# A change to a kernel

A Trainium2 kernel in raw Bass. Each change is traced through the code before it is run; then its result is given, and at the end why.

## The inputs

From the reference program:

~~~python
D_MODEL = 1024
BATCH = 1
SEQ = 1024
DEPTH = 1
D_MIX = D_MODEL
SB_HEAD_DIM = 64
D_SB = D_MIX // 2
SB_HEADS = D_SB // SB_HEAD_DIM
BLOCK_Q = 128
D_LRU = D_MIX // 4
LRU_BLOCKS = 4
LRU_BLOCK = D_LRU // LRU_BLOCKS
LRU_CONV_WIDTH = 4
LRU_C = 8.0
D_CONF = D_MIX // 4
CONF_CONV_WIDTH = 31
D_IN = 3 * D_SB + 2 * D_LRU + 2 * D_CONF
N_GROUPS = 4
EXPERTS_PER_GROUP = 8
N_EXPERTS = N_GROUPS * EXPERTS_PER_GROUP
TOP_K_FINE = 2
D_EXPERT = D_MODEL // 2
MOE_BLOCK = 256
EPS = 1e-6
DEPTH_2 = 2
GRID_W = 64
CTX_LEN = 256
DEEPNORM_ALPHA = (2 * DEPTH_2) ** 0.25
DEEPNORM_BETA = (8 * DEPTH_2) ** -0.25
LN_EPS = 1e-6
N_EVEN = (DEPTH_2 + 1) // 2
N_ODD = DEPTH_2 // 2
GLA_HEADS = 4
GLA_DK = 64
GLA_DV = 128
GLA_QK_W = GLA_HEADS * GLA_DK
GLA_V_W = GLA_HEADS * GLA_DV
GLA_GATE_RANK = 16
GLA_TAU = 16.0
GLA_CHUNK = 64
MLA_HEADS = 8
MLA_NOPE = 64
MLA_ROPE = 32
MLA_V = 64
MLA_Q_RANK = 256
MLA_KV_RANK = 128
MLA_V_W = MLA_HEADS * MLA_V
MLA_SCALE = (MLA_NOPE + MLA_ROPE) ** -0.5
def setup_inputs(seed=0):
    out = dict(first_inputs(seed))
    for name, value in second_inputs(seed + 1).items():
        if name != "x":
            out[name + "_2"] = value
    return out
def setup_inputs(seed=0):
    import zlib
    import numpy as np
    out = dict(_drawn_inputs(seed))
    spreads = {}
    factors = {'k_norm_g': 2.785,
     'lru_ba': 8.0,
     'lru_bx': 6.201,
     'conf_ln_b': 4.255,
     'conf_pw_b': 2.903,
     'ctx_2': 8.0,
     'c_ctx_2': 4.153,
     'ada_b_2': 5.148,
     'gla_b_2': 8.0,
     'gla_norm_g_2': 8.0,
     'mla_q_norm_g_2': 8.0,
     'mla_w_uq_2': 6.905,
     'mla_kv_norm_g_2': 8.0,
     'sgu_b_2': 4.841}
    for name, (base, spread) in spreads.items():
        noise = np.random.default_rng([zlib.crc32(name.encode()), seed]).standard_normal(out[name].shape)
        drawn = base * np.exp(spread * noise) if base else spread * noise
        out[name] = jnp.asarray(drawn.astype(out[name].dtype))
    for name, factor in factors.items():
        out[name] = (out[name] * factor).astype(out[name].dtype)
    return out
~~~

## The kernel

This version passes the check below. Parts that the changes do not touch are left out, as marked.

~~~python
from contextlib import ExitStack
import concourse.bass as bass
from concourse import mybir
F32 = mybir.dt.float32
F32R = mybir.dt.float32r
I32 = mybir.dt.int32
U32 = mybir.dt.uint32
ALU = mybir.AluOpType
ACT = mybir.ActivationFunctionType
AX = mybir.AxisListType.X
ADD, SUB, MUL, MAX, MIN = ALU.add, ALU.subtract, ALU.mult, ALU.max, ALU.min
EPS = 1e-6
# ... lines 13 to 16 left out
    def up(self, *key):
        self.n += self.step
        assert not Signal.settled or self.count[key] == self.n, (self.sem, key)
        self.count[key] = self.n
        return self.sem, self.step
    def at(self, *key):
        return self.sem, self.count[key] if Signal.settled else self.count.get(key, 0)
# ... lines 24 to 26 left out
    def up(self, *key):
        return self.base.up(self.stage, *key)
    def at(self, *key):
        return self.base.at(self.stage, *key)
# ... lines 31 to 42 left out
    def wait_ge(self, sem, value):
        if value > self.had.get(id(sem), 0):
            self.had[id(sem)] = value
            self.e.wait_ge(sem, value)
    def then(self, ins, sig, *key):
        ins.then_inc(*sig.up(*key))
        self.wait_ge(*sig.at(*key))
class Ring:
    def __init__(self, banks):
        self.banks, self.bank, self.before, self.empty = banks, {}, {}, {}
        self.start()
    def start(self):
        self.at, self.held = {}, {}
    def take(self, key, order):
        n = self.at.get(order, 0)
        self.at[order] = n + 1
        return self.take_bank(key, order[n % len(order)])
    def take_bank(self, key, b):
        self.bank[key] = b
        self.before[key] = self.held.get(b)
        self.held[b] = key
        return self.banks[b]
    def ps(self, *key):
        return self.banks[self.bank[key]]
    def emptied(self, *key):
        return self.empty.get(self.before[key], [])
    def frees(self, key, *counts):
        self.empty[key] = list(counts)
# ... lines 71 to 73 left out
T = 1024
NT = 8
D = 1024
# ... lines 77 to 90 left out
    same = (s // 64) == (t // 64)
# ... lines 92 to 122 left out
def build(nc, A, out):
    constants_at = {}
    at = 0
# ... lines 126 to 132 left out
    with ctx:
        MEM = ctx.enter_context(nc.sbuf_tensor("mem", [128, 401 * K4 // 2], F32))
        mem_at = nc.sbuf_base - 401 * K4 * 2
        CS = ctx.enter_context(nc.sbuf_tensor("cst", [128, NC - 256], F32))
        SM = ctx.enter_context(nc.sbuf_tensor("small", [128, 552], F32))
        PSM = ctx.enter_context(nc.psum_tensor("psm", [128, 8, 512], F32))
        PB = Ring([PSM[:, i, :] for i in range(8)])
# ... lines 140 to 146 left out
        def mem(kb, shape, p=128):
            n = 1
            for s in shape:
                n *= s
            o = round(kb * K4)
            ap = MEM[0:p, o:o + n]
            if len(shape) == 2:
                ap = ap.rearrange("p (a b) -> p a b", a=shape[0])
            if len(shape) == 3:
                ap = ap.rearrange("p (a b c) -> p a b c", a=shape[0], b=shape[1])
            return ap
# ... lines 158 to 163 left out
        def cst(name):
            o, n = constants_at[name]
            return CS[:, o:o + n]
# ... lines 167 to 172 left out
        def mm(p, o, l, r, start, stop):
            return p.e.matmul(o, l, r, start=start, stop=stop, skip_group_check=True)
# ... lines 175 to 179 left out
        def take(p, *key, order=ALL):
            ps = PB.take(key, order)
            for count in PB.emptied(*key):
                p.wait_ge(*count)
            return ps
        def take_bank(p, b, *key):
            ps = PB.take_bank(key, b)
            for count in PB.emptied(*key):
                p.wait_ge(*count)
            return ps
# ... lines 190 to 196 left out
        def rsqrt(p, o, src, n, s, *key):
            p.then(p.e.activation(o, src, ACT.Ln, scale=1.0 / n, bias=epsc[0:o.shape[0], 0:1]), s, "ln", *key)
            return p.e.activation(o, o, ACT.Exp, scale=-0.5)
        X = mem(0, [NT, D])
# ... lines 201 to 242 left out
            def frees(self, i, count):
                self.free[i] = count
# ... lines 245 to 263 left out
        slot_in = {kb: load(f"slot{kb}_in") for kb in (64, 72, 80, 88, 96, 104, 112, 128, 144, 147, 160)}
        def piece(kb, src, col, n=256):
# ... lines 266 to 276 left out
        mv = small(16)
        mvv = mv.rearrange("p (t k) -> p t k", k=2)
        rs8 = small(8)
        nb8 = small(8)
        sq8 = small(8)
        def bn_row(p, s, i, src, arrived=None):
# ... lines 283 to 287 left out
            p.e.bn_aggr(mvv[:, i, :], b).then_inc(*s.up("mv", i))
        class Turned:
# ... lines 290 to 310 left out
            def mean_square_vector(self, p, q=None):
                a, b = self.part(q)[0], self.part(q)[-1] + 1
                p.wait_ge(*self.dve.at("mv", b - 1))
                if not self.center:
                    p.then(p.e.tensor_tensor(sq8[:, a:b], mvv[:, a:b, 0], mvv[:, a:b, 0], MUL), self.dve, "sq", q)
                    p.e.tensor_tensor(sq8[:, a:b], sq8[:, a:b], mvv[:, a:b, 1], ADD).then_inc(*self.dve.up("ms", q))
            def stats_scalar(self, p, q=None):
                a, b = self.part(q)[0], self.part(q)[-1] + 1
                if not self.center:
                    p.wait_ge(*self.dve.at("ms", q))
                    src = sq8[:, a:b]
                else:
                    p.wait_ge(*self.dve.at("mv", b - 1))
                    src = mvv[:, a:b, 1]
                rsqrt(p, rs8[:, a:b], src, 1, self.act, "rs", q).then_inc(*self.act.up("rs", q))
            def center_vector(self, p, q=None):
                a, b = self.part(q)[0], self.part(q)[-1] + 1
                p.wait_ge(*self.act.at("rs", q))
                p.e.scalar_tensor_tensor(nb8[:, a:b], mvv[:, a:b, 0], -1.0, rs8[:, a:b], MUL, MUL).then_inc(*self.dve.up("nb", q))
            def norm_vector(self, p, q=None):
                if self.center:
                    p.wait_ge(*self.dve.at("nb", q))
                p.wait_ge(*self.act.at("rs", q))
# ... lines 334 to 340 left out
            def norm_scalar(self, p, q=None):
                if self.center:
                    p.wait_ge(*self.dve.at("nb", q))
                p.wait_ge(*self.act.at("rs", q))
# ... lines 345 to 402 left out
        XRP = mem(160, [2, 1027])
# ... lines 404 to 549 left out
        def qk_tail_tensor(p, k):
            ps = take(p, "qs", k, order=SB_ if k < 14 else LB_)
            p.wait_ge(*in_act.at("sq", k))
            mm(p, ps[:, :], cst("bd64"), sqb[k % 4], True, True).then_inc(*in_pe.up("qs", k))
        SPLIT_AT = {1: 5, 5: 6, 9: 7, 13: 8, 14: 9}
        def project_scalar(p, lru, conf):
# ... lines 556 to 578 left out
            for k, (e, half) in enumerate(QKT):
# ... lines 580 to 582 left out
                p.e.activation(sqb[k % 4], PB.ps("qk", k), ACT.Square).then_inc(*in_act.up("sq", k))
# ... lines 584 to 600 left out
        def qk_tail_scalar(p, k):
# ... lines 602 to 604 left out
            rsqrt(p, rb[k % 2], PB.ps("qs", k), 64, in_act, "r", k).then_inc(*in_act.up("r", k))
# ... lines 606 to 673 left out
        def lru_scalar(p):
# ... lines 675 to 680 left out
            for j in range(2):
                LT = XRP[:, j, 0:1024]
# ... lines 683 to 709 left out
                p.e.activation(LT, LT, ACT.Exp, scale=0.5).then_inc(*lru_act.up("root", j))
                for _ in range(4):
                    yield
        def lru_vector(p):
# ... lines 714 to 729 left out
            for j in range(2):
                LT = XRP[:, j, 0:1024]
                for _ in range(5):
                    yield
                for half in range(2):
                    s0 = slice(512 * half, 512 * half + 512)
                    p.wait_ge(*lru_act.at("2t", j, half))
                    p.e.tensor_tensor(LT[:, s0], LT[:, s0], LTM, SUB).then_inc(*lru_dve.up("one", j, half))
# ... lines 738 to 752 left out
        def conf_tensor(p):
# ... lines 754 to 760 left out
            for half in range(2):
                p.wait_ge(*conf_act.at("sq", half, 1))
# ... lines 763 to 765 left out
                s0 = slice(512 * half, 512 * half + 512)
                p.wait_ge(*conf_dve.at("silu", half, 1))
                p.wait_ge(*pw_in.at())
                for j in range(2):
                    cb = take(p, "cw", half, j, order=AZ)
                    mm(p, cb[:, :], pw[:, 0, 128 * j:128 * j + 128], CA[:, 0, s0], True, False)
                    mm(p, cb[:, :], pw[:, 1, 128 * j:128 * j + 128], CA[:, 1, s0], False, True).then_inc(*conf_pe.up("pw", half, j))
# ... lines 773 to 775 left out
        def conf_scalar(p):
            for _ in range(62):
                yield
            for half in range(2):
                s0 = slice(512 * half, 512 * half + 512)
                for j in range(2):
# ... lines 782 to 784 left out
                    p.e.activation(CQ[:, j, :], CA[:, j, s0], ACT.Square).then_inc(*conf_act.up("sq", half, j))
# ... lines 786 to 790 left out
                rsqrt(p, CR, PB.ps("cs", half), 256, conf_act, "r", half).then_inc(*conf_act.up("r", half))
                PB.frees(("cs", half), conf_act.at("ln", "r", half))
                for j in range(2):
                    p.wait_ge(*conf_dve.at("ln", half, j))
                    p.e.activation(CQ[:, j, :], CA[:, j, s0], ACT.Sigmoid).then_inc(*conf_act.up("e", half, j))
# ... lines 796 to 804 left out
        def conf_vector(p):
# ... lines 806 to 818 left out
            for half in range(2):
                s0 = slice(512 * half, 512 * half + 512)
# ... lines 821 to 826 left out
            for half in range(2):
                s0 = slice(512 * half, 512 * half + 512)
# ... lines 829 to 833 left out
                for j in range(2):
                    p.wait_ge(*conf_act.at("e", half, j))
                    p.e.tensor_tensor(CA[:, j, s0], CA[:, j, s0], CQ[:, j, :], MUL).then_inc(*conf_dve.up("silu", half, j))
# ... lines 837 to 858 left out
        wo_act, wo_dve, wo_pe = [Later(x, "wo") for x in (at_act, at_dve, at_pe)]
        def attention_sync(p):
# ... lines 861 to 864 left out
            for i in range(NT):
                if i == 6:
                    p.wait_ge(*wo_dve.at(1))
                p.e.dma_start(X[:, i, :], xs[:, i, :]).then_inc(*x_in[i].up("again"))
# ... lines 869 to 898 left out
                        out_sums_tensor(p, 0, t, take_bank(p, (7, 0)[t], "on", 0, t))
        def keys_tensor(p, s):
            hp, qt = ITEMS[s]
            n = 128 * qt + 128
            for c in range(1 + qt // 4):
# ... lines 904 to 907 left out
                for h in range(2):
                    q0 = 64 * h
# ... lines 910 to 957 left out
        def attention_scalar(p, conf):
# ... lines 959 to 961 left out
            p.e.activation(STEP[:, 383:384], cst("ident")[:, 127:128], ACT.Copy).then_inc(*at_act.up("step"))
# ... lines 963 to 1026 left out
        def left_vector(p, s):
# ... lines 1028 to 1031 left out
            for h in range(2):
                keep = KP[s % 3][:, h, 0:n][:, ::-1]
                p.e.tensor_tensor_scan(keep, keep, zero.broadcast_to([128, n]), 1.0, MUL, ADD).then_inc(*at_dve.up("left", s, h))
# ... lines 1035 to 1048 left out
        NSQ = [mem(kb, [512]) for kb in (TB, TB + 2, TB + 4, TB + 6, 144, 146, 148, 150)]
        NR = [mem(kb, [512]) for kb in (152, 154, 156, 158, 152, 154)]
        YH = [rounded(48 + 4 * j, 1024) for j in range(8)]
# ... lines 1052 to 1057 stand in the diff
        def out_sums_tensor(p, half, t, ps):
            j0, j1 = GROUPS[t]
            for j in range(j0, j1):
                p.wait_ge(*on_act.at("sq", half, j))
# ... lines 1062 to 1065 left out
        def out_squares_scalar(p, half, t):
# ... lines 1067 to 1069 left out
            for j in range(j0, j1):
                p.e.activation(NSQ[j], yt(j)[:, 512 * half:512 * half + 512], ACT.Square).then_inc(*on_act.up("sq", half, j))
# ... lines 1072 to 1077 left out
        def out_rsqrt(p, half, t):
            j0, j1 = GROUPS[t]
            p.wait_ge(*on_pe.at("sum", half, t))
            rsqrt(p, NR[3 * half + t], PB.ps("on", half, t), 128 * (j1 - j0), on_act, half, t).then_inc(*on_act.up("r", half, t))
# ... lines 1082 to 1089 left out
        def out_lo_vector(p, half, t):
            s0 = slice(512 * half, 512 * half + 512)
            j0, j1 = GROUPS[t]
            for j in range(j0, j1):
                p.wait_ge(*on_act.at("hi", half, j))
                p.e.tensor_tensor(YL[j][:, s0], yt(j)[:, s0], YH[j][:, s0].bitcast(F32), SUB).then_inc(*on_dve.up("lo", half, j))
        def w_out_part(p, i, q, js, ps, first, end):
            for j in js:
                last = mm3(p, ps[:, :], Y2, WO2_, j, slice(128 * i, 128 * i + 128), slice(512 * q, 512 * q + 512),
                           first and j == js[0], end and j == js[-1])
            if end:
                last.then_inc(*wo_pe.up(i, q))
        def w_out_tensor(p):
            own, mixed = (4, 5, 6, 7), (0, 1, 2, 3)
            p.wait_ge(*wo_dve.at(7))
            for i in range(3):
                for q in range(2):
                    ps = take(p, "wo", i, q)
                    for j in own:
                        p.wait_ge(*on_dve.at("lo", 0, j))
                        w_out_part(p, i, q, (j,), ps, j == own[0], False)
                    if i == 0 and q == 0:
                        out_sums_tensor(p, 0, 2, take(p, "on", 0, 2))
            p.wait_ge(*wo_dve.at(3))
            p.wait_ge(*on_dve.at("lo", 0, 3))
            for i in range(3):
                for q in range(2):
                    w_out_part(p, i, q, mixed, PB.ps("wo", i, q), False, True)
# ... lines 1118 to 1127 stand in the diff
                out_hi_scalar(p, 0, t)
            p.wait_ge(*at_dve.at("y", N_AT // 2 - 1))
            out_squares_scalar(p, 0, 2)
# ... lines 1131 to 1141 left out
        def w_out_vector(p):
# ... lines 1143 to 1151 left out
            for i in range(NT):
                p.wait_ge(*x_in[i].at("again"))
                for q in range(2):
                    s_ = slice(512 * q, 512 * q + 512)
                    p.wait_ge(*wo_pe.at(i, q))
                    p.e.tensor_tensor(X[:, i, s_], PB.ps("wo", i, q), X[:, i, s_], ADD).then_inc(*wo_dve.up("x", i, q))
                    PB.frees(("wo", i, q), wo_dve.at("x", i, q))
                if i == 0:
                    for t in range(3):
                        out_rows_vector(p, 1, t)
                    for t in range(3):
# ... lines 1163 to 1175 stand in the diff
            p.e.dma_start(cnd[:, 0:8], A["c_2"][0].rearrange("(p c) -> p c", c=8)).then_inc(*cond_in.up("c"))
            p.e.dma_start(cnd[:, 8:16], A["c_ctx_2"].rearrange("(p c) -> p c", c=8)).then_inc(*cond_in.up("all"))
            p.wait_ge(*on_pe.at("sum", 1, 2))
            p.e.memset(SCP, 0.0).then_inc(*ada_pool_.up("zero"))
        def ada_silu(p):
            p.wait_ge(*cond_in.at("all"))
# ... lines 1182 to 1195 stand in the diff
                    if a < b:
                        p.e.dma_start(dst[:, a - n0:b - n0],
                                      A["ada_w_2"][l].rearrange("(p c) n -> p c n", c=8)[:, 2 * k + h, a - 3072 * l:b - 3072 * l]
                                      ).then_inc(*ada_slot(i).up("ada", i, h, l))
        def ada_landed(i):
            return ada_slot(i).at("ada", i, 1, 0 if i < 4 else 1)
        def ada_sync(p):
# ... lines 1203 to 1210 stand in the diff
                ada_fetch(p, i)
        def ada_tensor(p, i0, i1):
            for i in range(i0, i1):
                g, k = i // 4, i % 4
                ps = take_bank(p, 5 + g, "ada", g) if k == 0 else PB.ps("ada", g)
                if k == 0:
                    p.wait_ge(*ada_act.at("silu"))
# ... lines 1218 to 1224 stand in the diff
                        last = mm(p, ps[32 * j:32 * j + 32, :], SCP[:, 2 * k + h, :], mem(ADA_AT[i][h], [2048])[:, 512 * j:512 * j + 512],
                                  False, k == 3 and h == 1)
# ... lines 1227 to 1232 stand in the diff
                n = 4 * g + j
# ... lines 1234 to 1310 stand in the diff
            for s in shape:
                n *= s
            ap = mem(rt_at[0], list(shape))
# ... lines 1314 to 1316 left out
        L = tmp(8, 36)
        LC, LF = L[:, :, 0:4], L[:, :, 4:36]
        i4 = cst("iota")[:, 0:4].unsqueeze(1).broadcast_to([128, 8, 4])
        i32_ = cst("iota")[:, 0:32].unsqueeze(1).broadcast_to([128, 8, 32])
# ... lines 1321 to 1338 left out
        def onehot(p, o, i, v, n, iota, idx, *key):
            p.then(p.e.tensor_tensor(o, i, bcast(v, n), ALU.is_equal), rt_dve, "eq", *key)
            p.then(p.e.tensor_scalar(o, o, -64.0, 64.0, MUL, ADD), rt_dve, "far", *key)
            p.then(p.e.tensor_tensor(o, o, iota, ADD), rt_dve, "at", *key)
            p.then(p.e.tensor_reduce(idx, o, AX, MIN), rt_dve, "first", *key)
# ... lines 1344 to 1347 left out
            p.then(p.e.tensor_scalar(o, o, 12582912.0, None, SUB), rt_dve, "whole", *key)
        def router_vector(p):
# ... lines 1350 to 1356 stand in the diff
            p.then(e.tensor_reduce(mc, LC, AX, MAX), rt_dve, "mc")
            e.tensor_tensor(ec, LC, bcast(mc, 4), SUB).then_inc(*rt_dve.up("ec"))
# ... lines 1359 to 1362 left out
            p.then(e.tensor_copy(mask.rearrange("p a (g e) -> p a g e", g=4), oc.unsqueeze(3).broadcast_to([128, 8, 4, 8])),
# ... lines 1364 to 1400 left out
            p.then(e.scalar_tensor_tensor(OV, PO, -float(CAP), CAPS.unsqueeze(1).broadcast_to([128, 8, 32]), ADD, ALU.is_ge), rt_dve, "over")
            p.then(e.tensor_tensor(OV, OV, BO.unsqueeze(1).broadcast_to([128, 8, 32]), MUL), rt_dve, "moved")
            p.then(e.tensor_tensor(PO, PO, OV, ADD), rt_dve, "slot")
            p.then(e.scalar_tensor_tensor(PO, RANK.unsqueeze(1).broadcast_to([128, 8, 32]), 128.0, PO, MUL, ADD), rt_dve, "place")
            for k, o in enumerate((o1, o2)):
                p.then(e.tensor_tensor(OV, PO, o, MUL), rt_dve, "of", k)
# ... lines 1407 to 1410 left out
            p.then(e.tensor_tensor(RH, cst("iota")[:, 0:NBLK].unsqueeze(1).broadcast_to([128, 16, NBLK]),
                                   BLK.unsqueeze(2).broadcast_to([128, 16, NBLK]), ALU.is_equal), rt_dve, "in block")
            e.tensor_tensor(RH, RH, cst("row").unsqueeze(2).broadcast_to([128, 16, NBLK]), MUL).then_inc(*rt_dve.up("row in block"))
            p.wait_ge(*rt_dve.at("slot in block"))
            for i in range(4):
                s_ = slice(4 * i, 4 * i + 4)
                e.tensor_tensor(SL[:, s_, :], cst("iota").unsqueeze(1).broadcast_to([128, 4, 128]),
                                SLOT[:, s_].unsqueeze(2).broadcast_to([128, 4, 128]), ALU.is_equal).then_inc(*rt_dve.up("in slot", i))
            io15 = cst("iota")[:, 0:15].unsqueeze(2).broadcast_to([128, 15, 32])
            p.then(e.tensor_tensor(EB, NVI.unsqueeze(1).broadcast_to([128, 15, 32]), io15, ALU.is_le), rt_dve, "eb")
# ... lines 1421 to 1442 left out
            p.then(e.tensor_reduce(SPARE, RIVAL, AX, ADD), rt_dve, "order")
# ... lines 1444 to 1448 left out
            p.then(p.e.scalar_tensor_tensor(ROW, ps, -1.0, ROW, ADD, ADD), rt_dve, "row")
# ... lines 1450 to 1462 left out
        def router_tensor(p):
            ps = take(p, "pos", order=FEW)
# ... lines 1465 to 1468 left out
            ps = take(p, "tot", order=FEW)
            p.wait_ge(*rt_dve.at("tot"))
            mm(p, ps[:, 0:32], cst("ones"), TOT, True, True).then_inc(*rt_pe.up("tot"))
        def table_tensor(p):
            ps = take(p, "tab", order=FEW)
# ... lines 1474 to 1478 left out
        def rows_pool(p):
            p.wait_ge(*n2_dve.at("h", 7))
# ... lines 1481 to 1500 left out
        for n, (nm, c, w) in turns:
            if n < NMB:
                for q in range(2):
                    for m, rank in enumerate(BLOCKS[n]):
# ... lines 1505 to 1509 left out
        WE = Pieces("experts", pieces, slot_in)
# ... lines 1511 to 1520 left out
        y_out = [load("y0_out"), load("y1_out")]
        moe_pe, moe_act, moe_dve, moe_pool = sig("moe_pe"), sig("moe_act"), sig("moe_dve"), sig("moe_pool")
# ... lines 1523 to 1530 stand in the diff
                if rank not in whose:
                    p.wait_ge(*rt_dve.at("experts in order"))
# ... lines 1533 to 1538 left out
                WE.fetch(p, i, *first.get(i, []), found=found)
# ... lines 1540 to 1544 left out
        def gather(p, n):
# ... lines 1546 to 1549 left out
            p.e.indirect_dma_start(out=XGB[k], out_offset=None, in_=h2d,
                                   in_offset=bass.IndirectOffsetOnAxis(ap=TAB[:, BLOCK_AT[n]:BLOCK_AT[n] + 1].bitcast(U32), axis=0),
                                   bounds_check=T - 1, oob_is_err=False).then_inc(*rows_in[k].up(n))
        def scatter(p, n):
# ... lines 1554 to 1556 left out
            p.e.indirect_dma_start(out=y2d, out_offset=bass.IndirectOffsetOnAxis(ap=TROW[:, BLOCK_AT[n]:BLOCK_AT[n] + 1].bitcast(U32), axis=0),
                                   in_=YBE[k], in_offset=None, bounds_check=2 * T - 1, oob_is_err=False).then_inc(*y_out[k].up(n))
        def experts_pool(p):
            p.wait_ge(*rt_dve.at("tab"))
            p.wait_ge(*h2_out.at(3))
            p.wait_ge(*h2_rest_out.at(7))
            gather(p, 0)
            p.wait_ge(*ada_pe.at(11))
# ... lines 1565 to 1586 left out
        def turn_tensor(p, n):
            k = n % 2
            p.wait_ge(*rows_in[k].at(n))
            for q in range(2):
                ps = take_bank(p, q, "x", n, q)
                for c in range(4):
                    last = p.e.transpose(ps[:, 128 * c:128 * c + 128], XGB[k][:, 4 * q + c::8], cst("ident"))
# ... lines 1594 to 1600 left out
        def block_products(p, n, ps, x, xf, mine, c, s_, first, end):
            if not whole_weights(n):
                w = WE.two[mine[0]]
                return mm3(p, ps[:, :], Two([x.hi], [x.lo]), Two([w.hi[c]], [w.lo[c]]), 0, slice(0, 128), s_, first, end)
# ... lines 1605 to 1795 left out
        def overflow_pool(p):
            for k in range(2):
                p.e.memset(XGO[k], 0.0).then_inc(*ov_pool.up(k))
            for b in range(NOV):
# ... lines 1800 to 1803 left out
                p.e.indirect_dma_start(out=XGO[k], out_offset=None, in_=h2d,
                                       in_offset=bass.IndirectOffsetOnAxis(ap=TAB[:, NMB + b:NMB + b + 1].bitcast(U32), axis=0),
                                       bounds_check=T - 1, oob_is_err=False).then_inc(*ov_rows[k].up(b))
# ... lines 1807 to 1809 left out
        def overflow_scatter(p, b):
# ... lines 1811 to 1813 left out
            p.e.indirect_dma_start(out=y2d, out_offset=bass.IndirectOffsetOnAxis(ap=TROW[:, NMB + b:NMB + b + 1].bitcast(U32), axis=0),
                                   in_=YBE[k], in_offset=None, bounds_check=2 * T - 1, oob_is_err=False).then_inc(*ov_y[k].up(b))
# ... lines 1816 to 1895 left out
        def moves_pool(p, tiles_):
            for i in tiles_:
                p.e.tensor_copy(XC[i], X[:, i, :]).then_inc(*moe_pool.up("moved", i))
# ... lines 1899 to 2065 left out
        def values_by_chunks(p, tiles_, w, nrm, group, order, then=None):
# ... lines 2067 to 2134 left out
        def latents_tensor(p):
            for t, (src, gain, nj, o, n, k) in enumerate(LATENTS):
                yield
                ps = take(p, "lat", t)
                for j in range(nj):
                    p.wait_ge(*ln_act.at("sq", k + j))
# ... lines 2141 to 2143 left out
        def latents_scalar(p):
# ... lines 2145 to 2151 left out
            for t, (src, gain, nj, o, n, k) in enumerate(LATENTS):
                for j in range(nj):
                    if t >= 3:
                        p.wait_ge(*ln_pe.at(t - 2))
                    p.e.activation(MSQ[(k + j) % 4][:, 0:n], src[:, j, o:o + n], ACT.Square).then_inc(*ln_act.up("sq", k + j))
# ... lines 2157 to 2160 left out
                rsqrt(p, MR[t % 2][:, 0:n], PB.ps("lat", t)[:, 0:n], 128 * nj, ln_act, t).then_inc(*ln_act.up("r", t))
# ... lines 2162 to 2370 left out
        def differences_vector(p, u):
# ... lines 2372 to 2378 left out
            p.e.tensor_tensor(KD[:, 0:256], GB[:, ce:ce + 1].broadcast_to([128, 256]), GB[:, 0:256], SUB).then_inc(*gl_dve.up("kd", u, 1))
# ... lines 2380 to 2623 left out
            p.e.tensor_copy(SS[:, state_order(k)[0], :], PB.ps("s0", u)[:, 0:128]).then_inc(*gl_dve.up("s", u, 0))
# ... lines 2625 to 2639 left out
        def gla_norm_vector(p, tau, heads):
            for n_ in heads:
                h, s0 = 2 * tau + n_ // 2, slice(512 * (n_ % 2), 512 * (n_ % 2) + 512)
# ... lines 2643 to 2647 left out
                p.e.tensor_tensor(YG[:, h, s0], nbuf(tau, n_), GG[:, h, s0], MUL).then_inc(*gl_dve.up("y", tau, n_))
# ... lines 2649 to 2671 left out
        ROPES = [(g_, half) for g_ in range(2) for half in range(2)]
# ... lines 2673 to 2677 left out
        def up_sync(p):
# ... lines 2679 to 2698 left out
            for i in range(NT):
                p.wait_ge(*x_in[i].at("kept"))
                p.e.dma_start(X[:, i, :], x2d[i]).then_inc(*x_in[i].up("x2"))
        UB = (2, 3, 0, 1, 4)
        def up_tensor(p):
# ... lines 2704 to 2712 left out
            for name, a, b in UP:
# ... lines 2714 to 2734 left out
                else:
                    ps = take(p, "mv", a, order=UB)
                    mm(p, ps[:, :], CKV[:, 128 * a:128 * a + 128], WKVV, True, True).then_inc(*up_pe.up("mv", a))
# ... lines 2738 to 2742 left out
        def up_scalar(p):
# ... lines 2744 to 2746 left out
            for name, a, b in UP:
# ... lines 2748 to 2766 left out
                else:
                    p.wait_ge(*up_pe.at("mv", a))
                    p.e.activation(MV[:, a, :], PB.ps("mv", a), ACT.Copy).then_inc(*up_act.up("mv", a))
# ... lines 2770 to 2778 left out
        def turned_queries_scalar(p, a, b):
            k, s0 = ROPES.index((a, b)), slice(512 * b, 512 * b + 512)
            p.wait_ge(*up_dve.at("qr", k))
            for q in (1, 3):
                p.e.activation(QT[64:96, 4 * a + q, s0], RQ[k % 2][32 * q:32 * q + 32, :], ACT.Copy).then_inc(*up_act.up("qt", k, q))
        def up_vector(p):
            gla_read(p)
            p.wait_ge(*rope_in.at())
            for half in range(2):
                s0 = slice(512 * half, 512 * half + 512)
# ... lines 2789 to 2793 left out
                p.e.tensor_tensor(RT1[64:96, :], PB.ps("kr", half)[64:96, :], ROP[64:96, 1, s0], MUL).then_inc(*up_dve.up("krs", half))
# ... lines 2795 to 2798 left out
            for name, a, b in UP:
# ... lines 2800 to 2809 left out
                elif name == "rope":
                    k, s0 = ROPES.index((a, b)), slice(512 * b, 512 * b + 512)
                    p.wait_ge(*up_pe.at("qp", k))
                    p.wait_ge(*(up_dve.at("qr", k - 1) if k else up_dve.at("kr", 1)))
                    p.e.tensor_tensor(RT1, PB.ps("qp", k), ROP[:, 1, s0], MUL).then_inc(*up_dve.up("qs", k))
# ... lines 2815 to 2818 left out
                    p.e.tensor_copy(QT[64:96, 4 * a + 2, s0], RQ[k % 2][64:96, :]).then_inc(*up_dve.up("qt", k))
# ... lines 2820 to 2838 left out
        def up_done(p):
            p.wait_ge(*up_pe.at("mv", 9))
            p.wait_ge(*up_act.at("mv", 9))
# ... lines 2842 to 2881 left out
        def ones_scalar(p, n):
            P, hd = divmod(n, 2)
            p.e.activation(KHI[P][hd][96:97, :], cst("ones")[96:97, 0:1].broadcast_to([1, 1280]), ACT.Copy).then_inc(*ml_act.up("ones", P, hd))
# ... lines 2885 to 2981 left out
        def scores_of_pair(p, t):
            hp, half, i = STEPS[t]
            P, s0, k0 = hp % 2, slice(512 * half, 512 * half + 512), slice(128 * i, 128 * i + 128)
            for hd in range(2):
# ... lines 2986 to 2993 left out
                mm(p, ps[:, :], KLO[h][0:96, k0], QHI[P][hd][0:96, s0], False, True).then_inc(*ml_pe.up("s", t, hd))
# ... lines 2995 to 3006 left out
        def values_tensor(p, t):
# ... lines 3008 to 3011 left out
            p.wait_ge(*up_act.at("mv", 9))
# ... lines 3013 to 3032 left out
        def latent_scalar(p):
            p.wait_ge(*up_pe.at("mv", 9))
# ... lines 3035 to 3087 left out
        class Post:
# ... lines 3089 to 3105 left out
            def rows_sync(self, p):
                l = self.layer
                p.wait_ge(*ada_out.at(11))
                p.e.dma_start(self.G, ada_d[l, 0:1, 2048:3072].broadcast_to([128, 1024])).then_inc(*self.rows_in[0].up())
                p.e.dma_start(self.P1, A["post_ln_g_2"][l:l + 1, :].broadcast_to([128, 1024])).then_inc(*self.rows_in[1].up())
                p.e.dma_start(self.P2, A["post_ln_b_2"][l:l + 1, :].broadcast_to([128, 1024])).then_inc(*self.rows_in[2].up())
# ... lines 3112 to 3155 left out
            def scalar(self, p, beside=lambda i: None):
                for i in range(NT):
                    p.wait_ge(*self.dve.at("mv", i))
                    rsqrt(p, rs8[:, i:i + 1], mvv[:, i, 1:2], 1, self.act, i).then_inc(*self.act.up("r", i))
# ... lines 3160 to 3167 left out
            def vector(self, p, beside=lambda i: None):
                self.before(p)
                p.wait_ge(*self.rows_in[0].at())
                for i in range(NT):
# ... lines 3172 to 3184 left out
                    p.e.scalar_tensor_tensor(nb8[:, i:i + 1], mvv[:, i, 0:1], -1.0, rs8[:, i:i + 1], MUL, MUL).then_inc(*self.dve.up("nb", i))
# ... lines 3186 to 3246 left out
        def odd_sync(p):
            for i in range(NT):
# ... lines 3249 to 3253 left out
                p.e.dma_start(x3d[i], X[:, i, :]).then_inc(*x_in[i].up("kept again"))
            p.wait_ge(*nO.pe.at(0, 7))
            p.e.dma_start(DFC, A["k_small"][:, NC - 256:NC]).then_inc(*dfc_in.up())
            p.e.dma_start(SGUB, A["sgu_b_2"].rearrange("a g t -> a (g t)").broadcast_to([128, 512])).then_inc(*sgub_in.up())
# ... lines 3258 to 3331 left out
        def odd_scalar(p):
# ... lines 3333 to 3351 left out
            for n, (name, j0) in enumerate(CHANNELS):
                if n == 4:
                    p.wait_ge(*od_dve.at("mv", 31))
                    rsqrt(p, VR, VMV[:, :, 1], 1, od_act, "v").then_inc(*od_act.up("vr"))
# ... lines 3356 to 3416 left out
        def odd_vector(p):
# ... lines 3418 to 3429 left out
            for i in range(8):
                p.wait_ge(*od_act.at("v", i))
                for g_ in range(4):
                    n_ = 4 * i + g_
                    p.then(p.e.bn_stats(VST[:, n_, :], VT[:, i, 128 * g_:128 * g_ + 128]), od_dve, "bn", n_)
                    p.e.bn_aggr(VMV[:, n_, :], VST[:, n_, :]).then_inc(*od_dve.up("mv", n_))
# ... lines 3436 to 3493 left out
        def spatial_vector(p):
            p.wait_ge(*sgub_in.at())
            for g_ in range(4):
                for half in range(2):
                    k = 2 * g_ + half
                    u = UT[:, g_, half_of(half)]
                    bb = SGUB[:, 128 * g_:128 * g_ + 128].unsqueeze(1).broadcast_to([128, 4, 128])
# ... lines 3501 to 3530 left out
        def out_sync(p):
# ... lines 3532 to 3537 left out
            p.wait_ge(*h2_out.at(3))
            p.wait_ge(*h2_rest_out.at(7))
# ... lines 3540 to 3557 left out
        def tensor(e):
# ... lines 3559 to 3561 left out
            project_tensor(p, lru_tensor(p), conf)
            attention_tensor(p, conf)
# ... lines 3564 to 3572 stand in the diff
            even_tensor(p, latents_tensor(p))
            gla_tensor(p)
# ... lines 3575 to 3637 left out
        for engine in (tensor, scalar, vector, gpsimd, sync):
# ... lines 3639 to 3665 left out
~~~

## The check

Each version is built for the chip and then run in the instruction-level simulator with its race detector on. The run must end, and the outputs must be finite and agree with the reference within bounds. A version can fail by a data race, a semaphore race, a deadlock, NaN or inf, wrong values, a read of memory that it has not written, or a refusal by the build. The simulator fills memory that was never written with NaN and refuses most reads of bytes that still belong to an earlier tile.

## Change 1, to the kernel above

~~~diff
--- before.py
+++ after.py
@@ -1052,6 +1052,7 @@
         YL = [rounded(32 + 4 * j if j < 4 else 152.25 + 4 * j, 1024) for j in range(8)]
         Y2, WO2_ = Two(YH, YL), Two(WH, WL)
         GROUPS = ((4, 6), (6, 8), (0, 4))
+        WOB = (0, 1, 2, 3)
         on_pe, on_act, on_dve = sig("on_pe"), sig("on_act"), sig("on_dve")
         def yt(j):
             return YT[:, j, :] if j < 4 else YB[:, j - 4, :] if j < 6 else YC[:, j - 6, :]
@@ -1118,10 +1119,17 @@
                 if i == 0:
                     for t in range(3):
                         out_sums_tensor(p, 1, t, take(p, "on", 1, t))
+            ada_tensor(p, 0, 2)
             for i in range(3, NT):
                 p.wait_ge(*on_dve.at("lo", i // 4, 3))
                 for q in range(2):
-                    w_out_part(p, i, q, own + mixed, take(p, "wo", i, q), True, True)
+                    w_out_part(p, i, q, own + mixed, take(p, "wo", i, q, order=WOB), True, True)
+                if i == 3:
+                    ada_tensor(p, 2, 3)
+                elif i == 4:
+                    ada_tensor(p, 3, 4)
+                elif i == 5:
+                    rows_turned_tensor(p, 0, (4, 6))
         def w_out_scalar(p):
             attention_read(p)
             for t in range(2):
@@ -1163,13 +1171,19 @@
                         out_lo_vector(p, 1, t)
                 p.wait_ge(*wo_dve.at("x", i, 1))
                 bn_row(p, n2_dve, i, X[:, i, :])
+                for g, (a, b) in enumerate(ROWS):
+                    if i == b - 1:
+                        rows_square_vector(p, g)
+                        if g == 1:
+                            rows_turned_vector(p, 0)
+                        rows_scaled_vector(p, g)
         ada_d = nc.dram_tensor("ada_d", [2, 2, 3072], F32).ap()
         cnd = small(16)
         SCP = mem(192.5, [8, 32])
-        BIA = mem(193.5, [512], p=12)
+        BIA = mem(193.5, [256], p=24)
         ARW = [mem(kb, [512]) for kb in (32, 51.5, 53.5)]
-        ADA_AT = [(144, 152), (184.5, 104), (64, 72), (80, 88), (160, 168), (112, 120), (184.5, 176), (64, 72), (80, 88), (160, 168), (112, 120),
-                  (184.5, 176)]
+        ADA_AT = [(144, 152), (184.5, 104), (184.5, 104), (144, 152), (64, 72), (80, 88), (160, 168), (112, 120), (176, 96), (64, 72), (80, 88), (160, 168)]
+        ADA_AFTER = {2: 1, 3: 0, 9: 4, 10: 5, 11: 6}
         cond_in, bias_in, ada_out = load("cond_in"), load("ada_bias_in"), load("ada_out")
         ada_pe, ada_act, ada_pool_ = sig("ada_pe"), sig("ada_act"), sig("ada_pool")
         def ada_pool(p):
@@ -1182,14 +1196,13 @@
             p.wait_ge(*ada_pool_.at("zero"))
             p.e.activation(SCP[:, :, 0:2], cnd.rearrange("p (m c) -> p c m", m=2), ACT.Silu).then_inc(*ada_act.up("silu"))
         def ada_slot(i):
-            return slot_in[{184.5: 104}.get(ADA_AT[i][0], ADA_AT[i][0])]
+            return slot_in[{184.5: 104, 176: 96}.get(ADA_AT[i][0], ADA_AT[i][0])]
         def ada_fetch(p, i):
             g, k = i // 4, i % 4
-            if i >= 5:
-                p.wait_ge(*ada_pe.at(i - 5))
-            if i == 5:
-                p.wait_ge(*n2_pe.at("t", 0, 7))
-                p.wait_ge(*h2_out.at(3))
+            if i in ADA_AFTER:
+                p.wait_ge(*ada_pe.at(ADA_AFTER[i]))
+            elif i >= 2:
+                p.wait_ge(*wo_pe.at(7, 1))
             for h in range(2):
                 dst, n0 = mem(ADA_AT[i][h], [2048]), 2048 * g
                 for l, (a, b) in enumerate(((n0, min(n0 + 2048, 3072)), (max(n0, 3072), n0 + 2048))):
@@ -1203,8 +1216,8 @@
             p.wait_ge(*on_dve.at("y", 1, 3))
             ada_fetch(p, 0)
             p.wait_ge(*on_pe.at("sum", 1, 2))
+            p.e.dma_start(BIA, A["ada_b_2"].rearrange("l (h n) -> (l h) n", n=256)).then_inc(*bias_in.up())
             ada_fetch(p, 1)
-            p.e.dma_start(BIA, A["ada_b_2"].rearrange("l (h n) -> (l h) n", n=512)).then_inc(*bias_in.up())
             p.e.dma_start(G2R, A["norm2_g"].broadcast_to([128, 1024])).then_inc(*g2_in.up())
             norm2_sync(p)
             for i in range(2, 12):
@@ -1218,7 +1231,9 @@
                     p.wait_ge(*bias_in.at())
                     for j in range(4):
                         n = 4 * g + j
-                        mm(p, ps[32 * j:32 * j + 32, :], cst("ident")[0:12, n:n + 1].broadcast_to([12, 32]), BIA, True, False)
+                        for v in range(2):
+                            mm(p, ps[32 * j:32 * j + 32, 256 * v:256 * v + 256],
+                               cst("ident")[0:24, 2 * n + v:2 * n + v + 1].broadcast_to([24, 32]), BIA, v == 0, False)
                 p.wait_ge(*ada_landed(i))
                 for h in range(2):
                     for j in range(4):
@@ -1227,6 +1242,7 @@
                 last.then_inc(*ada_pe.up(i))
         def ada_rows(p, g):
             p.wait_ge(*ada_pe.at(4 * g + 3))
+            p.wait_ge(*wo_pe.at(7, 1))
             p.then(p.e.activation(ARW[g], PB.ps("ada", g), ACT.Copy), ada_act, "rows", g)
             PB.frees(("ada", g), ada_act.at("rows", g))
             for j in range(4):
@@ -1234,77 +1250,105 @@
                 p.e.dma_start(ada_d[n // 6, :, 512 * (n % 6):512 * (n % 6) + 512], ARW[g][32 * j:32 * j + 2, :]).then_inc(*ada_out.up(n))
         h2d = nc.dram_tensor("h2d", [T, D], F32).ap()
         y2d = nc.dram_tensor("y2d", [2 * T, D], F32).ap()
-        H2T = mem(128, [8, T])
-        WR = mem(33, [8, 36])
+        H2T = [mem(kb, [8, 512]) for kb in (144, 128)]
+        WR = mem(194.5, [8, 36])
         G2R = mem(196, [1024])
-        H2 = [mem(kb, [D]) for kb in (112, 116, 120, 124, 96, 100, 104, 108)]
+        H2 = [mem(kb, [D]) for kb in (184.5, 188.5, 104, 108)] * 2
+        ROWS = ((0, 4), (4, 6), (6, 7), (7, 8))
         LT = mem(60, [512])
         FEW = (0, 1, 2, 3, 4)
         wr_in, g2_in, h2_out, h2_rest_out = load("wr_in"), load("g2_in"), load("h2_out"), load("h2_rest_out")
         n2_pe, n2_act, n2_dve = sig("n2_pe"), sig("n2_act"), sig("n2_dve")
         def norm2_sync(p):
-            p.wait_ge(*wo_pe.at(7, 1))
             p.e.dma_start(WR[:, :, 0:4], A["router_coarse"][0].rearrange("(p c) g -> p c g", c=8)).then_inc(*wr_in.up("c"))
             p.e.dma_start(WR[:, :, 4:36], A["router_fine"][0].rearrange("(p c) g -> p c g", c=8)).then_inc(*wr_in.up("all"))
+        def rows_square_vector(p, g):
+            a, b = ROWS[g]
+            p.wait_ge(*n2_dve.at("mv", b - 1))
+            p.then(p.e.tensor_tensor(sq8[:, a:b], mvv[:, a:b, 0], mvv[:, a:b, 0], MUL), n2_dve, "sq", g)
+            p.e.tensor_tensor(sq8[:, a:b], sq8[:, a:b], mvv[:, a:b, 1], ADD).then_inc(*n2_dve.up("ms", g))
+        def rows_scaled_vector(p, g):
+            a, b = ROWS[g]
+            p.wait_ge(*n2_act.at("rs", g))
+            p.wait_ge(*g2_in.at())
+            if g == 0:
+                p.wait_ge(*ada_pe.at(2))
+            else:
+                p.wait_ge(*n2_pe.at("t", 0, 7))
+                p.wait_ge(*h2_out.at(3))
+            for i in range(a, b):
+                p.e.scalar_tensor_tensor(H2[i], X[:, i, :], rs8[:, i:i + 1], G2R, MUL, MUL).then_inc(*n2_dve.up("h", i))
+        def rows_turned_vector(p, q):
+            for c in range(1, 8, 2):
+                p.wait_ge(*n2_pe.at("t", q, c))
+                p.wait_ge(*(wo_pe.at(7, 1) if q else ada_pe.at(3)))
+                p.e.tensor_copy(H2T[q][:, c, :], PB.ps("h2", q, c)).then_inc(*n2_dve.up("t", q, c))
+                PB.frees(("h2", q, c), n2_dve.at("t", q, c))
         def norm2_vector(p):
-            p.wait_ge(*n2_dve.at("mv", 7))
-            p.then(p.e.tensor_tensor(sq8, mvv[:, :, 0], mvv[:, :, 0], MUL), n2_dve, "sq")
-            p.e.tensor_tensor(sq8, sq8, mvv[:, :, 1], ADD).then_inc(*n2_dve.up("ms"))
-            p.wait_ge(*n2_act.at("rs"))
-            p.wait_ge(*g2_in.at())
-            for q in range(2):
-                for j in range(4):
-                    i = 4 * q + j
-                    if i == 6:
-                        p.wait_ge(*ada_pe.at(1))
-                    p.e.scalar_tensor_tensor(H2[i], X[:, i, :], rs8[:, i:i + 1], G2R, MUL, MUL).then_inc(*n2_dve.up("h", i))
-                for c in range(1, 8, 2):
-                    p.wait_ge(*n2_pe.at("t", q, c))
-                    p.e.tensor_copy(H2T[:, c, 512 * q:512 * q + 512], PB.ps("h2", q, c)).then_inc(*n2_dve.up("t", q, c))
-                    PB.frees(("h2", q, c), n2_dve.at("t", q, c))
+            rows_turned_vector(p, 1)
+        def rows_turned_scalar(p, q):
+            for c in range(0, 8, 2):
+                p.wait_ge(*n2_pe.at("t", q, c))
+                p.wait_ge(*(wo_pe.at(7, 1) if q else ada_pe.at(3)))
+                p.e.activation(H2T[q][:, c, :], PB.ps("h2", q, c), ACT.Copy).then_inc(*n2_act.up("t", q, c))
+                PB.frees(("h2", q, c), n2_act.at("t", q, c))
+        def rows_root_scalar(p, g):
+            a, b = ROWS[g]
+            p.wait_ge(*n2_dve.at("ms", g))
+            rsqrt(p, rs8[:, a:b], sq8[:, a:b], 1, n2_act, "rs", g).then_inc(*n2_act.up("rs", g))
+        def rows_out_scalar(p, g):
+            for i in range(*ROWS[g]):
+                p.wait_ge(*n2_dve.at("h", i))
+                p.e.dma_start(h2d[128 * i:128 * i + 128, :], H2[i]).then_inc(*(h2_rest_out if g else h2_out).up(i))
         def norm2_scalar(p):
             ada_silu(p)
             p.e.preload_act_table_set(LN_EXP)
-            p.wait_ge(*n2_dve.at("ms"))
-            rsqrt(p, rs8, sq8, 1, n2_act, "rs").then_inc(*n2_act.up("rs"))
-            for q in range(2):
+            rows_root_scalar(p, 0)
+            rows_out_scalar(p, 0)
+            rows_root_scalar(p, 1)
+            rows_turned_scalar(p, 0)
+            rows_out_scalar(p, 1)
+            rows_root_scalar(p, 2)
+            rows_out_scalar(p, 2)
+            rows_root_scalar(p, 3)
+            rows_out_scalar(p, 3)
+            logits_scalar(p, 0)
+            rows_turned_scalar(p, 1)
+            logits_scalar(p, 1)
+            PB.frees(("logits",), n2_act.at("logits", 1))
+        def logits_scalar(p, q):
+            s0 = slice(256 * q, 256 * q + 256)
+            p.wait_ge(*n2_pe.at("logits", q))
+            p.e.activation(LT[0:36, s0], PB.ps("logits")[0:36, s0], ACT.Copy)
+            p.e.activation(LT[64:100, s0], PB.ps("logits")[64:100, s0], ACT.Copy).then_inc(*n2_act.up("logits", q))
+        def rows_turned_tensor(p, q, order):
+            for c in range(8):
+                ps = take(p, "h2", q, c, order=order)
                 for j in range(4):
-                    i = 4 * q + j
-                    p.wait_ge(*n2_dve.at("h", i))
-                    p.e.dma_start(h2d[128 * i:128 * i + 128, :], H2[i]).then_inc(*(h2_rest_out if q else h2_out).up(i))
-                for c in range(0, 8, 2):
-                    p.wait_ge(*n2_pe.at("t", q, c))
-                    p.e.activation(H2T[:, c, 512 * q:512 * q + 512], PB.ps("h2", q, c), ACT.Copy).then_inc(*n2_act.up("t", q, c))
-                    PB.frees(("h2", q, c), n2_act.at("t", q, c))
-            p.wait_ge(*n2_pe.at("logits"))
-            p.e.activation(LT[0:36, :], PB.ps("logits")[0:36, :], ACT.Copy)
-            p.e.activation(LT[64:100, :], PB.ps("logits")[64:100, :], ACT.Copy).then_inc(*n2_act.up("logits"))
-            PB.frees(("logits",), n2_act.at("logits"))
-        def norm2_tensor(p):
-            ada_tensor(p, 0, 2)
-            for q in range(2):
-                for c in range(8):
-                    ps = take(p, "h2", q, c, order=FEW)
-                    for j in range(4):
-                        p.wait_ge(*n2_dve.at("h", 4 * q + j))
-                        last = p.e.transpose(ps[:, 128 * j:128 * j + 128], H2[4 * q + j][:, c::8], cst("ident"))
-                    last.then_inc(*n2_pe.up("t", q, c))
-                ada_tensor(p, 2 + q, 3 + q)
-            ps = take(p, "logits", order=FEW)
+                    p.wait_ge(*n2_dve.at("h", 4 * q + j))
+                    last = p.e.transpose(ps[:, 128 * j:128 * j + 128], H2[4 * q + j][:, c::8], cst("ident"))
+                last.then_inc(*n2_pe.up("t", q, c))
+        def logits_tensor(p, q):
+            ps = PB.ps("logits") if q else take_bank(p, 7, "logits")
             p.wait_ge(*wr_in.at("all"))
             for c in range(8):
-                for q in range(2):
-                    p.wait_ge(*(n2_dve if c % 2 else n2_act).at("t", q, c))
-                    last = mm(p, ps[64 * q:64 * q + 36, :], WR[:, c, :], H2T[:, c, 512 * q:512 * q + 512], c == 0, c == 7)
-            last.then_inc(*n2_pe.up("logits"))
-            p.wait_ge(*n2_act.at("logits"))
+                p.wait_ge(*(n2_dve if c % 2 else n2_act).at("t", q, c))
+                for r in range(2):
+                    last = mm(p, ps[64 * r:64 * r + 36, 256 * q:256 * q + 256], WR[:, c, :], H2T[q][:, c, 256 * r:256 * r + 256],
+                              c == 0, c == 7)
+            last.then_inc(*n2_pe.up("logits", q))
+        def norm2_tensor(p):
+            logits_tensor(p, 0)
+            rows_turned_tensor(p, 1, FEW)
+            logits_tensor(p, 1)
             for i in range(NT):
-                q0 = 64 * (i // 4)
-                ps = PB.ps("tokens", i // 4) if i % 4 else take(p, "tokens", i // 4, order=FEW)
-                last = p.e.transpose(ps[:, 36 * (i % 4):36 * (i % 4) + 36], LT[q0:q0 + 36, 128 * (i % 4):128 * (i % 4) + 128],
-                                     cst("ident")[q0:q0 + 36, q0:q0 + 36])
+                q, h, j = i // 4, i % 4 // 2, i // 4 * 2 + i % 2
+                p.wait_ge(*n2_act.at("logits", q))
+                ps = PB.ps("tokens", h) if j else take(p, "tokens", h, order=FEW)
+                last = p.e.transpose(ps[:, 36 * j:36 * j + 36], LT[64 * h:64 * h + 36, 128 * j:128 * j + 128],
+                                     cst("ident")[64 * h:64 * h + 36, 64 * h:64 * h + 36])
             last.then_inc(*n2_pe.up("tokens"))
-            ada_tensor(p, 4, 8)
+            ada_tensor(p, 4, 9)
         rt_at = [34.5]
         def tmp(*shape):
             n = 1
@@ -1350,7 +1394,8 @@
             e = p.e
             p.wait_ge(*n2_pe.at("tokens"))
             for q in range(2):
-                last = e.tensor_copy(L[:, 4 * q:4 * q + 4, :], PB.ps("tokens", q)[:, 0:144].rearrange("p (a b) -> p a b", a=4))
+                last = e.tensor_copy(L.rearrange("p (a q b) n -> p q a (b n)", a=2, q=2)[:, q],
+                                     PB.ps("tokens", q)[:, 0:144].rearrange("p (a b) -> p a b", a=2))
             p.then(last, rt_dve, "logits")
             for q in range(2):
                 PB.frees(("tokens", q), rt_dve.at("logits"))
@@ -1523,8 +1568,7 @@
         def cols(parts, n):
             return [x[:, 128 * c:128 * c + 128] for x in parts for c in range(n)]
         def experts_sync(p):
-            first = {0: [n2_pe.at("t", 1, 7), h2_rest_out.at(7)], 1: [ada_pe.at(7)], 2: [ada_pe.at(8)],
-                     3: [ada_pe.at(10)], 4: [n2_pe.at("logits")], 5: [n2_pe.at("logits")], 6: [ada_pe.at(9)]}
+            first = {0: [ada_pe.at(8), h2_rest_out.at(7), n2_pe.at("t", 1, 7)], 1: [ada_pe.at(9)], 2: [ada_pe.at(10)], 3: [ada_pe.at(7)], 4: [n2_pe.at("logits", 1)], 5: [n2_pe.at("logits", 1)], 6: [ada_pe.at(11)]}
             whose = {r: r for r in range(HEADS)}
             for i in range(len(pieces)):
                 nm, c, rows_, rank, n = source[i]
@@ -3564,9 +3608,8 @@
             w_out_tensor(p)
             norm2_tensor(p)
             router_tensor(p)
-            ada_tensor(p, 8, 10)
+            ada_tensor(p, 9, 12)
             table_tensor(p)
-            ada_tensor(p, 10, 12)
             experts_tensor(p)
             context_tensor(p)
             overflow(p, "tensor", overflow_tensor)
~~~

### Trace

1. Hunks, in order.
 - `WOB = (0, 1, 2, 3)`: bank order for the later `wo` tiles.
 - `w_out_tensor`: `ada_tensor` 0 to 3 and the row transposes of q=0 move between the `wo` tiles; transposes use banks 4 and 6.
 - `w_out_vector`: norm2 work by `ROWS` groups after tiles 3, 5, 6, 7.
 - `BIA` becomes 24 x 256; `ADA_AT` is remapped; `ADA_AFTER` replaces the `i - 5` rule; slot key 96 is added.
 - `ada_fetch`/`ada_sync`: new waits, and the bias load goes first.
 - Bias matmuls split in two, `v`.
 - `ada_rows` gains `wo_pe.at(7, 1)`.
 - `H2T` splits into 144 and 128; `WR` moves from 33 to 194.5; `H2` has four slots used twice.
 - Logits become two halves in bank 7; the tokens layout changes.
 - `router_vector` copies through a new view of `L`.
 - `experts_sync` has new first waits; `ada_tensor(9, 12)` runs after the router.

2. Bytes. `SCP` is 8*32*4 = 1 KiB, 192.5 to 193.5. `BIA` is 256*4 = 1 KiB, to 194.5. `WR` is 8*36*4 = 1152 B, 194.5 to 195.625. `G2R` starts at 196. No overlap. Is `WR` loaded too early, since `norm2_sync` lost `p.wait_ge(*wo_pe.at(7, 1))`? That wait suited address 33, inside `YL[0]` (32 to 36). At 194.5 the sync queue has already passed `on_pe.at("sum", 1, 2)`. The former `BIA` covered 193.5 to 195.5 under that same wait. The sliver 195.5 to 195.625 has no printed owner.

3. Bias values. `ada_b_2` as `(l h) n`, n=256, gives 2*12 = 24 rows. Chunk n = 4g+j of 512 is rows 2n and 2n+1, selected by `2 * n + v`. For g=2, j=3: rows 22 and 23. Does `v == 0` as start harm the other half? It clears the bits of bank x quadrant j; v=1 then finds clear bits on its columns and overwrites, and later products accumulate. The Trainium skill's PSUM page describes this idiom. K=24 with outputs at 32j is legal.

4. Ada buffers. i=0 uses (144,152); i=1 (184.5,104); i=2 the same after `ada_pe` 1; i=3 (144,152) after `ada_pe` 0. i=4..8 wait `wo_pe.at(7, 1)`, as 64 to 104, 112 to 128 and 160 to 184 may hold weights, `YH` or `YL` (168.25 to 184.25). i=9, 10, 11 reuse the slots of 4, 5, 6 and wait for exactly those. Slot key 96 exists in `slot_in`. `ada_landed` names h=1 with l=0 for g=0, else l=1, the last DMA issued, so it is the full count. Each semaphore's earlier load was consumed before reuse.

5. `H2` slots. Group 0 writes 184.5, 188.5, 104, 108 after `ada_pe.at(2)`, the last reader of that pair. Groups 1 to 3 overwrite only after `n2_pe.at("t", 0, 7)` and `h2_out.at(3)`, covering transposes and all four DMA reads. `H2T[0]` (144 to 160) is written by both engines after `ada_pe.at(3)`; `H2T[1]` (128 to 144) after `wo_pe.at(7, 1)`.

6. Can the interleaving deadlock? Tensor: wo 0-2, ada 0-1, wo 3, ada 2, wo 4, ada 3, wo 5, transposes, wo 6, 7. Vector after tile 3 waits `rs 0` and `ada_pe` 2; both come without tile 4. wo 4 takes banks 2, 3; wo 5 takes 0, 1, freed by tile 3's adds, which precede that vector wait. Vector at tile 5 needs wo 5, issued before the transposes. It posts `ms 1` first. Scalar then does `rows_root_scalar(1)` and afterwards `rows_turned_scalar(0)`, so bank 4 is released for c=2 and vector releases bank 6 for c=3. `rows_scaled_vector(p, 1)` then finds `rs 1`, t(0,7) and the DMAs already issued. wo 6 uses 2, 3 and wo 7 uses 0, 1. Groups 2 and 3 have scalar waiting in the same order as vector. No cycle appears. Ada 0 also needs `silu`, which follows `w_out_scalar`; of tensor's work, the printed half-1 work needs sums and wo tile 0's products, all issued before ada 0. The left-out placement of sync and pool calls is not judged.

7. Banks. Ada group 0 holds bank 5; wo is confined to 0-3, transposes to 4 and 6. Group 1 takes bank 6 at i=4, after `h2` c=7 is freed by vector. Group 2 takes bank 7 at i=8, after `PB.frees(("logits",), ...)`. FEW never reaches 5 to 7.

8. Bank 7 collision? Scalar reads logits columns 0:256 while tensor may begin half 1. The first half-1 matmul waits `n2_act.at("t", 1, 0)`. Scalar runs `logits_scalar(p, 0)` before `rows_turned_scalar(p, 1)`; the skill gives ScalarE a strict FIFO queue, and that count includes the earlier `logits` increment. Half 1's start clears bits only, and half 0 has finished accumulating and been read.

9. Index check. Half q, block r: rows 64r, columns 256q. Token tile i has q=i//4, h=(i%4)//2, column 256q+128(i%2) = 128j with j=2q+i%2. i=0 → h 0, j 0, take; i=2 → h 1, j 0, take; i=5 → h 0, j 3; i=7 → h 1, j 3. The `L` view has tile 4a+2q+b, source offset 72a+36b = 36j. Both sides are [128, 2, 72]. Values match.

10. `LT` (60 to 62) lies in `YH[3]`; it is first written after `n2_pe` logits 0, issued behind wo 7 on the in-order matmul stream, and after h 7, which follows x(7,1). `ARW[0]` at 32 lies in `YL[0]`: the new `wo_pe.at(7, 1)` in `ada_rows` covers it.

11. Experts' first loads. The old waits locate pieces: piece 0 at 96, 1 at 64, 2 at 80, 3 at 112, 6 at 160. New last users: 96 by ada 8, with 104 also by `H2` (h2_rest_out 7, t(1,7)); 64 by ada 9; 80 by ada 10; 112 by ada 7; 160 by ada 11. Each entry names its reader. Pieces 4 and 5 wait logits 1, after both `H2T` halves were read. The exact slot of each piece is left out, but the mapping is consistent throughout.

12. rsqrt by groups: `rs8[:, a:b]`, `sq8[:, a:b]` are disjoint slices; chained Ln/Exp waits through `then`; vector waits `rs g`. `n2_dve.at("mv", b - 1)` covers the group's statistics.

13. Weighing: no fault follows from the printed lines. The riskiest new access is the half-1 logits write to bank 7 beside scalar's read of half 0, closed by `p.wait_ge(*(n2_dve if c % 2 else n2_act).at("t", q, c))`. Residual doubt is the unprinted owner of 195.5 and the hidden queue order. The forecast is a pass.

Verdict before the run: it passes the check (chance of passing: 80 in 100).

### Result

The version passed the check. It also gave the right result on a Trainium2 chip.

## Why change 1 passed

A near version failed with a data race:

~~~text
PsumBankConflict: PSUM bank conflict (core 0): PE WRITE(psm) and the earlier PE WRITE(psm) both use PSUM bank 4, partitions 0-31, and nothing orders them: the earlier instruction is PE instruction #2226 and engine PE is only synchronized with PE instructions through #2208. PSUM collision: two Tensor Engine matmuls from different row tiles (stationary operands at SBUF partitions 0 and 64, tiling mode 64x128) write the same PSUM bank quadrant (partitions 0-127 and 0-127) without ordering. The PE array runs different row tiles of one tiling mode concurrently; on trn2 this is NRT error 1004 (PSUM_COLLISION) at 4 or more fp32 columns per matmul and silently wrong sums at 1-2 columns.
[cut]
~~~

From that version to this one:

~~~diff
--- before.py
+++ after.py
@@ -1343,8 +1343,9 @@
             logits_tensor(p, 1)
             for i in range(NT):
-                q, r, o = i // 4, 64 * (i % 4 // 2), 256 * (i // 4) + 128 * (i % 2)
+                q, h, j = i // 4, i % 4 // 2, i // 4 * 2 + i % 2
                 p.wait_ge(*n2_act.at("logits", q))
-                ps = PB.ps("tokens", q) if i % 4 else take(p, "tokens", q, order=FEW)
-                last = p.e.transpose(ps[:, 36 * (i % 4):36 * (i % 4) + 36], LT[r:r + 36, o:o + 128], cst("ident")[r:r + 36, r:r + 36])
+                ps = PB.ps("tokens", h) if j else take(p, "tokens", h, order=FEW)
+                last = p.e.transpose(ps[:, 36 * j:36 * j + 36], LT[64 * h:64 * h + 36, 128 * j:128 * j + 128],
+                                     cst("ident")[64 * h:64 * h + 36, 64 * h:64 * h + 36])
             last.then_inc(*n2_pe.up("tokens"))
             ada_tensor(p, 4, 9)
@@ -1394,5 +1395,6 @@
             p.wait_ge(*n2_pe.at("tokens"))
             for q in range(2):
-                last = e.tensor_copy(L[:, 4 * q:4 * q + 4, :], PB.ps("tokens", q)[:, 0:144].rearrange("p (a b) -> p a b", a=4))
+                last = e.tensor_copy(L.rearrange("p (a q b) n -> p q a (b n)", a=2, q=2)[:, q],
+                                     PB.ps("tokens", q)[:, 0:144].rearrange("p (a b) -> p a b", a=2))
             p.then(last, rt_dve, "logits")
             for q in range(2):
~~~

The easiest place to break was the eight token transposes. Each contracts only 36 partitions of `LT`, starting at 0 or 64, so they run in two row tiles. The rule, from the message and the Trainium skill's PSUM page, is that different row tiles must not write one PSUM bank at once.

In the near version the bank followed `q = i // 4` while the rows followed `64 * (i % 4 // 2)`. Bank `tokens` 0 received row 0 for i = 0, 1 and row 64 for i = 2, 3, and `tokens` 1 likewise. Nothing orders these within the loop. The message names starts 0 and 64, mode 64x128, bank 4. The edit that removed the fault touches only that loop and the copy that reads its banks, so the pair is two transposes of that loop; the message does not say which two.

This version chooses both by one index: `ps = PB.ps("tokens", h) if j else take(p, "tokens", h, order=FEW)` with `LT[64 * h:64 * h + 36, ...]`. Bank `tokens` 0 sees only row 0 (i = 0, 1, 4, 5), and `tokens` 1 only row 64 (i = 2, 3, 6, 7). The `L.rearrange` copy restores tile order. The kernel before the change was protected by the same pairing: `q0 = 64 * (i // 4)` with bank `i // 4`.

The trace in hindsight. The forecast was right. No step's argument fails, but two phrases are too wide. In step 1 the bias load does not go first: it moves ahead of `ada_fetch(p, 1)` and still follows `ada_fetch(p, 0)`. In step 7 `wo` is confined to banks 0 to 3 only from tile 3 on; tiles 0 to 2 keep the default order. No step tested the deciding risk: step 9 recounted h, j and the `L` view correctly (i = 5 gives h 0, j 3) but checked only values, not which row tile writes which bank. The trace's riskiest access, bank 7 in step 8, is closed as it said. The pass settles, for the checker, the doubt of step 2 over 195.5 to 195.625 and that of step 6 over hidden queue placement. Step 11 rested on left-out piece addresses, inferred from the old waits; the pass agrees with them.

To carry over. When a change reorders small matmuls or transposes whose operands start at different SBUF partitions, list for each PSUM bank quadrant the row tiles of one tiling mode that write it, and check that only one does or that a wait or an explicit drain separates them.
